# A change to a kernel

A Trainium2 kernel in Tile. Each change is traced through the code before it is run; then its result is given, and at the end why.

## The inputs

From the reference program:

~~~python
D_MODEL = 2048
BATCH = 1
SEQ = 1024
DEPTH = 1
N_MIXERS = 4
MIX_WIDTH = D_MODEL
RMS_EPS = 1e-6
NEG_INF = -1e30
S5_GROUP = 16
S5_GROUPS = MIX_WIDTH // S5_GROUP
S5_STATE = 64
S5_DT_MIN = 1e-3
S5_DT_MAX = 1e-1
DIFF_HEADS = 16
DIFF_HEAD_DIM = MIX_WIDTH // (2 * DIFF_HEADS)
Q_BLOCK = 128
MOBA_HEADS = 16
MOBA_HEAD_DIM = MIX_WIDTH // MOBA_HEADS
MOBA_BLOCK = 256
MOBA_TOPK = 3
MOBA_Q_CHUNK = 16
SWA_Q_HEADS = 32
SWA_KV_HEADS = 4
SWA_HEAD_DIM = MIX_WIDTH // SWA_Q_HEADS
SWA_WINDOW = 128
kernel_name = 'hybrid_s5_diff_moba_swa_trunk'
_drawn_inputs = setup_inputs
def setup_inputs(seed: int = 0) -> dict:
    key = jax.random.key(seed)
    ks = jax.random.split(key, 32)
    f32 = jnp.float32
    d, e = D_MODEL, MIX_WIDTH
    n_a, n_b, n_c, n_d = (_n_layers_of(0), _n_layers_of(1), _n_layers_of(2), _n_layers_of(3))
    g, p, c = S5_GROUPS, S5_STATE, S5_GROUP
    def nrm(k, shape, scale):
        return jax.random.normal(k, shape, f32) * scale
    swa_cols = SWA_Q_HEADS * SWA_HEAD_DIM + 2 * SWA_KV_HEADS * SWA_HEAD_DIM + e
    n_idx = jnp.arange(p, dtype=f32)
    return {
        'x': nrm(ks[0], (BATCH, SEQ, d), 1.0),
        'pre_norm': 1.0 + nrm(ks[1], (DEPTH, d), 0.02),
        'post_norm': 1.0 + nrm(ks[2], (DEPTH, d), 0.02),
        's5_w_in': nrm(ks[3], (n_a, d, 2 * e), d ** -0.5),
        's5_a_re': -0.5 + nrm(ks[4], (n_a, g, p), 0.01),
        's5_a_im': math.pi * n_idx + nrm(ks[5], (n_a, g, p), 0.01),
        's5_log_dt': jax.random.uniform(ks[6], (n_a, g), f32, math.log(S5_DT_MIN), math.log(S5_DT_MAX)),
        's5_b_re': nrm(ks[7], (n_a, g, p, c), (2 * c) ** -0.5),
        's5_b_im': nrm(ks[8], (n_a, g, p, c), (2 * c) ** -0.5),
        's5_c_re': nrm(ks[9], (n_a, g, c, p), 0.5),
        's5_c_im': nrm(ks[10], (n_a, g, c, p), 0.5),
        's5_d': nrm(ks[11], (n_a, e), 1.0),
        's5_w_glu': nrm(ks[12], (n_a, e, e), e ** -0.5),
        's5_b_glu': nrm(ks[13], (n_a, e), 0.01),
        's5_w_out': nrm(ks[14], (n_a, e, d), e ** -0.5),
        'diff_w_in': nrm(ks[15], (n_b, d, 4 * e), d ** -0.5),
        'diff_lq1': nrm(ks[16], (n_b, DIFF_HEAD_DIM), 0.1),
        'diff_lk1': nrm(ks[17], (n_b, DIFF_HEAD_DIM), 0.1),
        'diff_lq2': nrm(ks[18], (n_b, DIFF_HEAD_DIM), 0.1),
        'diff_lk2': nrm(ks[19], (n_b, DIFF_HEAD_DIM), 0.1),
        'diff_subln': 1.0 + nrm(ks[20], (n_b, 2 * DIFF_HEAD_DIM), 0.02),
        'diff_w_out': nrm(ks[21], (n_b, e, d), e ** -0.5),
        'moba_w_in': nrm(ks[22], (n_c, d, 4 * e), d ** -0.5),
        'moba_w_out': nrm(ks[23], (n_c, e, d), e ** -0.5),
        'swa_w_in': nrm(ks[24], (n_d, d, swa_cols), d ** -0.5),
        'swa_sinks': nrm(ks[25], (n_d, SWA_Q_HEADS), 0.5),
        'swa_w_out': nrm(ks[26], (n_d, e, d), e ** -0.5),
    }
def setup_inputs(seed=0):
    import zlib
    import numpy as np
    out = dict(_drawn_inputs(seed))
    spreads = {}
    factors = {'post_norm': 3.904, 's5_a_re': 8.0, 's5_b_glu': 8.0}
    for name, (base, spread) in spreads.items():
        noise = np.random.default_rng([zlib.crc32(name.encode()), seed]).standard_normal(out[name].shape)
        drawn = base * np.exp(spread * noise) if base else spread * noise
        out[name] = jnp.asarray(drawn.astype(out[name].dtype))
    for name, factor in factors.items():
        out[name] = (out[name] * factor).astype(out[name].dtype)
    return out
~~~

## The kernel

This version passes the check below.

~~~python
import math
from collections import deque
from contextlib import ExitStack
import concourse.bass as bass
import concourse.tile as tile
from concourse import mybir
from concourse._compat import with_exitstack
F32 = mybir.dt.float32
F32R = mybir.dt.float32r
I32 = mybir.dt.int32
AF = mybir.ActivationFunctionType
OP = mybir.AluOpType
AX = mybir.AxisListType
EPS = 1e-6
NS = 8
NK = 128
GC = 16
NP = 64
MAGIC = 1.5 * 2.0 ** 23
def _poly(op, v, out, z, coefs):
    op(v.tensor_scalar, out, z, coefs[0], coefs[1], op0=OP.mult, op1=OP.add)
    for c in coefs[2:]:
        op(v.tensor_tensor, out, out, z, op=OP.mult)
        op(v.tensor_scalar, out, out, c, None, op0=OP.add)
def _exp(op, v, pool, out, x, shape):
    xc = pool.tile(shape, F32, name="ex_x")
    n = pool.tile(shape, F32, name="ex_n")
    r = pool.tile(shape, F32, name="ex_r")
    p = pool.tile(shape, F32, name="ex_p")
    e = pool.tile(shape, I32, name="ex_e")
    op(v.tensor_scalar, xc, x, -87.0, 88.0, op0=OP.max, op1=OP.min)
    op(v.tensor_scalar, n, xc, 1.44269504088896341, MAGIC, op0=OP.mult, op1=OP.add)
    op(v.tensor_scalar, n, n, -MAGIC, None, op0=OP.add)
    op(v.scalar_tensor_tensor, r, n, -0.693359375, xc, op0=OP.mult, op1=OP.add)
    op(v.scalar_tensor_tensor, r, n, 2.12194440e-4, r, op0=OP.mult, op1=OP.add)
    _poly(op, v, p, r, [1.9875691500e-4, 1.3981999507e-3, 8.3334519073e-3, 4.1665795894e-2,
                        1.6666665459e-1, 5.0000001201e-1])
    op(v.tensor_tensor, p, p, r, op=OP.mult)
    op(v.tensor_tensor, p, p, r, op=OP.mult)
    op(v.tensor_tensor, p, p, r, op=OP.add)
    op(v.tensor_scalar, p, p, 1.0, None, op0=OP.add)
    op(v.tensor_scalar, e, n, 127.0, 2.0 ** 23, op0=OP.add, op1=OP.mult)
    op(v.tensor_tensor, out, p, e.bitcast(F32), op=OP.mult)
def _rsqrt(nc, pool, dst, var, tag, n=1):
    v = nc.vector
    r = pool.tile([128, n], F32, name=tag + "_r")
    t = pool.tile([128, n], F32, name=tag + "_t")
    nc.scalar.activation(r, var, AF.Sqrt)
    v.reciprocal(r, r)
    v.tensor_tensor(t, r, r, op=OP.mult)
    v.tensor_tensor(t, t, var, op=OP.mult)
    v.tensor_scalar(t, t, -0.5, 1.5, op0=OP.mult, op1=OP.add)
    v.tensor_tensor(dst, r, t, op=OP.mult)
@with_exitstack
def s5_trunk_kernel(ctx: ExitStack, tc: tile.TileContext, x, pre_norm, post_norm, w_in, a_re, a_im,
                    log_dt, b_re, b_im, c_re, c_im, d_skip, w_glu, b_glu, w_out, out):
    nc = tc.nc
    v, act, pe = nc.vector, nc.scalar, nc.tensor
    D = x.shape[2]
    KT = D // 128
    G = D // GC
    HB = G // 4
    E2 = 2 * D
    x, out = x[0], out[0]
    w_in, w_glu, w_out = w_in[0], w_glu[0], w_out[0]
    consts = ctx.enter_context(tc.tile_pool(name="consts", bufs=1))
    actp = ctx.enter_context(tc.tile_pool(name="acts", bufs=4 * KT))
    wp = ctx.enter_context(tc.tile_pool(name="weights", bufs=3))
    ev = ctx.enter_context(tc.tile_pool(name="evac", bufs=3))
    ps = ctx.enter_context(tc.tile_pool(name="psum", bufs=4, space=bass.MemoryType.PSUM))
    dram = ctx.enter_context(tc.tile_pool(name="scratch", bufs=1, space=bass.MemoryType.DRAM))
    ctx.enter_context(tc.manual_schedule())
    def bank(tag):
        return ps.tile([128, 512], F32, tag=tag, name="ps_" + tag)
    pieces = []
    units = [(0, (0,)), (1, (0,)), (0, (1,)), (1, (1,))] + [(t, (0, 1)) for t in range(2, 2 * KT)]
    for t, _ in units:
        for k0 in range(0, KT, 4):
            pieces.append(("in", t, k0))
    for half in range(2):
        for n in range(D // 512):
            for kt in range(KT):
                pieces.append(("glu", n, kt))
        for n in range(D // 512):
            for kt in range(KT):
                pieces.append(("out", n, kt))
    last = len(pieces) - KT
    raw_t, hi_t, lo_t = {}, {}, {}
    def rows_cg(w, kt, c0):
        n = w.shape[1]
        return bass.AP(tensor=w.tensor, offset=w.offset + kt * 128 * n + c0,
                       ap=[[n, GC], [GC * n, 8], [1, 512]])
    def load_piece(i, ahead=False):
        if i >= len(pieces) or i >= last and not ahead:
            return
        kind, a, b = pieces[i]
        r = wp.tile([128, 512], F32, name="w_raw") if i < last else ev.tile([128, 512], F32, name="ev")
        raw_t[i] = r
        if kind == "in":
            src = w_in[b * 128:(b + 4) * 128, a * 128:(a + 1) * 128].rearrange("(k p) n -> p k n", p=128)
            nc.sync.dma_start(r.rearrange("p (k n) -> p k n", k=4), src)
        else:
            nc.sync.dma_start(r, rows_cg(w_glu if kind == "glu" else w_out, b, a * 512))
    def split_piece(i):
        if i >= len(pieces) or i not in raw_t:
            return
        r = raw_t.pop(i)
        if i >= last:
            h, l = actp.tile([128, 512], F32R, name="act"), actp.tile([128, 512], F32R, name="act")
        else:
            h, l = wp.tile([128, 512], F32R, name="w_hi"), wp.tile([128, 512], F32R, name="w_lo")
        if pieces[i][0] == "out":
            rv, hv, lv = r, h, l
        else:
            rv = r.rearrange("p (j g c) -> p j c g", j=4, c=GC)
            hv = h.rearrange("p (j c g) -> p j c g", j=4, c=GC)
            lv = l.rearrange("p (j c g) -> p j c g", j=4, c=GC)
        act.activation(hv, rv, AF.Copy)
        v.tensor_tensor(lv, rv, hv.bitcast(F32), op=OP.subtract)
        hi_t[i], lo_t[i] = h, l
    ident = consts.tile([128, 128], F32)
    kio = consts.tile([128, 128], F32)
    cmask = consts.tile([128, GC], F32)
    sgn = consts.tile([128, 1], F32)
    hpi = consts.tile([128, 1], F32)
    nc.gpsimd.iota(kio, pattern=[[1, 128]], base=0, channel_multiplier=-1,
                   allow_small_or_imprecise_dtypes=True)
    v.tensor_scalar(ident, kio, 0.0, None, op0=OP.is_equal)
    nc.gpsimd.iota(kio, pattern=[[1, 128]], base=0, channel_multiplier=0,
                   allow_small_or_imprecise_dtypes=True)
    v.tensor_tensor(cmask, ident[:, 0:16], ident[:, 32:48], op=OP.add)
    v.tensor_tensor(cmask, cmask, ident[:, 64:80], op=OP.add)
    v.tensor_tensor(cmask, cmask, ident[:, 96:112], op=OP.add)
    v.memset(sgn[0:64], 1.0)
    v.memset(sgn[64:128], -1.0)
    v.memset(hpi, math.pi / 2)
    gain = consts.tile([128, KT], F32)
    bhalf = consts.tile([128, KT], F32)
    dcol = consts.tile([128, HB], F32)
    tab2 = consts.tile([128, 3, G // 2], F32)
    tab_d = dram.tile([128, HB, 264], F32, name="tab_d")
    pw_d = dram.tile([8, G, 2, NP], F32, name="pw_d")
    bb_d = dram.tile([GC, G, 2, NP], F32, name="bb_d")
    u_d = [dram.tile([NS, GC, 8, NK], F32, name=f"u_d{t}") for t in range(KT)]
    g_d = [dram.tile([NS, GC, 8, NK], F32, name=f"g_d{t}") for t in range(KT)]
    z_d = [dram.tile([2, 128, 512], F32, name=f"z_d{t}") for t in range(KT)]
    NHP = 3
    hp_d = [dram.tile([128, 2, 128], F32, name=f"hp_d{i}") for i in range(NHP)]
    xk = x.rearrange("(k s) d -> s k d", s=NS)
    NQ = KT // 4
    p0 = ExitStack()
    keep = p0.enter_context(tc.tile_pool(name="keep", bufs=1))
    p0s = ExitStack()
    sm = p0s.enter_context(tc.tile_pool(name="small", bufs=1))
    ldt = sm.tile([G, 1], F32, name="ldt")
    lr = sm.tile([G, NP], F32, name="lr")
    li = sm.tile([G, NP], F32, name="li")
    gtmp = sm.tile([2 * KT, 128], F32, name="gtmp")
    dtmp = sm.tile([HB, 4, 32], F32, name="dtmp")
    rstd = sm.tile([128, NS], F32, name="rstd")
    var = sm.tile([128, NS], F32, name="var")
    ssq = sm.tile([128, NS, NQ], F32, name="ssq")
    act.activation(rstd[:, 0:1], hpi, AF.Sqrt)
    nc.gpsimd.dma_start(gtmp[:KT], pre_norm[0].rearrange("(k p) -> k p", p=128))
    nc.gpsimd.dma_start(gtmp[KT:], b_glu[0].rearrange("(k p) -> k p", p=128))
    v.memset(dtmp, 0.0)
    nc.gpsimd.dma_start(dtmp[:, :, :GC], d_skip[0].rearrange("(h j c) -> h j c", j=4, c=GC))
    hT = {}
    dg = {}
    xa = {}
    for s in range(4):
        for c in range(NQ):
            t = actp.tile([128, 512], F32, name="act")
            nc.sync.dma_start(t, xk[s][:, c * 512:(c + 1) * 512])
            xa[s, c] = t
    load_piece(0)
    for t, src in ((ldt, log_dt.rearrange("a g -> g a")), (lr, a_re[0]), (li, a_im[0])):
        nc.sync.dma_start(t, src)
    load_piece(1)
    load_piece(2)
    for half in range(2):
        for kt in range(KT):
            hT[kt, half] = (actp.tile([128, 512], F32R, name="act"), actp.tile([128, 512], F32R, name="act"))
    p0x = ExitStack()
    xp = p0x.enter_context(tc.tile_pool(name="xload", bufs=4))
    def load_x(s):
        t = xp.tile([128, D], F32, name="x_t")
        nc.sync.dma_start(t, xk[s])
        for c in range(NQ):
            xa[s, c] = t[:, c * 512:(c + 1) * 512]
    sqa = ev.tile([128, 512], F32, name="ev_t", bufs=2)
    sqv = ev.tile([128, 512], F32, name="ev")
    def sq_x(s, c):
        if c % 2 == 0:
            act.activation(sqa, xa[s, c], AF.Square, accum_out=ssq[:, s, c:c + 1])
        else:
            v.scalar_tensor_tensor(sqv, xa[s, c], 1.0, xa[s, c], op0=OP.mult, op1=OP.mult,
                                   accum_out=ssq[:, s, c:c + 1])
    def rstd_x(s0, n):
        c = slice(s0, s0 + n)
        v.tensor_reduce(var[:, c], ssq[:, c], axis=AX.X, op=OP.add)
        v.tensor_scalar(var[:, c], var[:, c], 1.0 / D, EPS, op0=OP.mult, op1=OP.add)
        _rsqrt(nc, sm, rstd[:, c], var[:, c], "xr%d" % n, n)
        for s in range(s0, s0 + n):
            dg[s] = xp.tile([128, 128], F32, name="dg%d" % (s % 4), bufs=1)
            v.tensor_scalar(dg[s], ident, rstd[:, s:s + 1], None, op0=OP.mult)
    def trans_x(half, kt, bk=None, js=(0, 1, 2, 3)):
        if kt >= KT:
            return
        pb = bank("s") if bk is None else bk
        c, o = divmod(kt * 128, 512)
        for j in js:
            pe.matmul(pb[:, j * 128:(j + 1) * 128], lhsT=xa[4 * half + j, c][:, o:o + 128], rhs=dg[4 * half + j],
                      start=True, stop=True)
        if js[-1] < 3:
            return pb
        h, l = hT[kt, half]
        act.activation(h, pb, AF.Copy, scale=gain[:, kt:kt + 1])
        v.scalar_tensor_tensor(l, pb, gain[:, kt:kt + 1], h.bitcast(F32), op0=OP.mult, op1=OP.subtract)
    ops = deque()
    def fill(n):
        for _ in range(n):
            if ops:
                ops.popleft()()
    def chain(lst):
        def op(f, *a, **k):
            lst.append(lambda: f(*a, **k))
        return op
    def small(name):
        return sm.tile([G, NP], F32, name=name)
    def merge(a, b):
        while a or b:
            for q in (a, b):
                if q:
                    ops.append(q.popleft())
    op = chain(ops)
    dt = sm.tile([G, 1], F32, name="dt")
    _exp(op, v, sm, dt, ldt, [G, 1])
    mag, th, lrdt = small("mag"), small("th"), small("lrdt")
    op(v.tensor_scalar, th, li, dt, None, op0=OP.mult)
    op(v.tensor_scalar, lrdt, lr, dt, None, op0=OP.mult)
    qa, qb = deque(), deque()
    _exp(chain(qa), v, sm, mag, lrdt, [G, NP])
    op = chain(qb)
    n_, r_, z_ = small("n_"), small("r_"), small("z_")
    op(v.tensor_scalar, n_, th, 2.0 / math.pi, MAGIC, op0=OP.mult, op1=OP.add)
    op(v.tensor_scalar, n_, n_, -MAGIC, None, op0=OP.add)
    op(v.scalar_tensor_tensor, r_, n_, -1.5703125, th, op0=OP.mult, op1=OP.add)
    op(v.scalar_tensor_tensor, r_, n_, -4.837512969970703125e-4, r_, op0=OP.mult, op1=OP.add)
    op(v.scalar_tensor_tensor, r_, n_, -7.54978995489188e-8, r_, op0=OP.mult, op1=OP.add)
    op(v.tensor_tensor, z_, r_, r_, op=OP.mult)
    sn, cs = small("sn"), keep.tile([G, NP], F32, name="cs")
    _poly(op, v, sn, z_, [-1.9515295891e-4, 8.3321608736e-3, -1.6666654611e-1])
    op(v.tensor_tensor, sn, sn, z_, op=OP.mult)
    op(v.tensor_tensor, sn, sn, r_, op=OP.mult)
    op(v.tensor_tensor, sn, sn, r_, op=OP.add)
    merge(qa, qb)
    op = chain(qa)
    _poly(op, v, cs, z_, [2.443315711809948e-5, -1.388731625493765e-3, 4.166664568298827e-2])
    op(v.tensor_tensor, cs, cs, z_, op=OP.mult)
    op(v.tensor_scalar, cs, cs, -0.5, None, op0=OP.add)
    op(v.tensor_tensor, cs, cs, z_, op=OP.mult)
    op(v.tensor_scalar, cs, cs, 1.0, None, op0=OP.add)
    op = chain(qb)
    m_, am, cq, sq_ = small("m_"), small("am"), small("cq"), keep.tile([G, NP], F32, name="sq_")
    op(v.tensor_scalar, m_, n_, 0.25, MAGIC, op0=OP.mult, op1=OP.add)
    op(v.tensor_scalar, m_, m_, -MAGIC, None, op0=OP.add)
    op(v.scalar_tensor_tensor, m_, m_, -4.0, n_, op0=OP.mult, op1=OP.add)
    op(v.tensor_scalar, am, m_, -1.0, None, op0=OP.mult)
    op(v.tensor_tensor, am, am, m_, op=OP.max)
    op(v.tensor_scalar, cq, am, -1.0, 1.0, op0=OP.mult, op1=OP.add)
    op(v.tensor_scalar, sq_, am, -1.0, 2.0, op0=OP.mult, op1=OP.add)
    op(v.tensor_tensor, sq_, sq_, m_, op=OP.mult)
    merge(qa, qb)
    pw = keep.tile([G, 9, 2, NP], F32, name="pw")
    pr, pi = pw[:, :, 0], pw[:, :, 1]
    ta = sm.tile([G, 4, NP], F32, name="ta")
    tb = sm.tile([G, 4, NP], F32, name="tb")
    ab_r, ab_i = pr[:, 1], pi[:, 1]
    op = chain(ops)
    op(v.tensor_tensor, ta[:, 0], cs, cq, op=OP.mult)
    op(v.tensor_tensor, tb[:, 0], sn, sq_, op=OP.mult)
    op(v.tensor_tensor, ta[:, 1], sn, cq, op=OP.mult)
    op(v.tensor_tensor, tb[:, 1], cs, sq_, op=OP.mult)
    op(v.tensor_tensor, ta[:, 0], ta[:, 0], tb[:, 0], op=OP.subtract)
    op(v.tensor_tensor, ta[:, 1], ta[:, 1], tb[:, 1], op=OP.add)
    op(v.tensor_tensor, ab_r, ta[:, 0], mag, op=OP.mult)
    op(v.tensor_tensor, ab_i, ta[:, 1], mag, op=OP.mult)
    op = chain(qa)
    den, fr, fi, am1, t3, t4 = z_, sq_, cs, cq, lrdt, th
    op(v.tensor_tensor, den, lr, lr, op=OP.mult)
    op(v.tensor_tensor, t4, li, li, op=OP.mult)
    op(v.tensor_scalar, am1, ab_r, -1.0, None, op0=OP.add)
    op(v.tensor_tensor, den, den, t4, op=OP.add)
    op(v.tensor_tensor, t3, am1, lr, op=OP.mult)
    op(v.tensor_tensor, t4, ab_i, li, op=OP.mult)
    op(v.reciprocal, den, den)
    op(v.tensor_tensor, t3, t3, t4, op=OP.add)
    op(v.tensor_tensor, t4, am1, li, op=OP.mult)
    op(v.tensor_tensor, fr, t3, den, op=OP.mult)
    op(v.tensor_tensor, t3, ab_i, lr, op=OP.mult)
    op(v.tensor_tensor, t3, t3, t4, op=OP.subtract)
    op(v.tensor_tensor, fi, t3, den, op=OP.mult)
    ch = keep.tile([G, 3, NP], F32, name="ch")
    tau = sn
    op(v.tensor_tensor, am, mag, mag, op=OP.mult)
    op(v.tensor_scalar, tau, r_, 4.0 / math.pi, None, op0=OP.mult)
    op(v.tensor_tensor, am, am, am, op=OP.mult)
    op(v.tensor_scalar, m_, tau, MAGIC, -MAGIC, op0=OP.add, op1=OP.add)
    op(v.tensor_tensor, ch[:, 0], am, am, op=OP.mult)
    op(v.tensor_tensor, tau, tau, m_, op=OP.subtract)
    op(v.tensor_scalar, ch[:, 1], tau, 96.0, -96.0, op0=OP.add, op1=OP.add)
    op(v.tensor_tensor, ch[:, 2], tau, ch[:, 1], op=OP.subtract)
    op = chain(qb)
    op(v.memset, pr[:, 0], 1.0)
    op(v.memset, pi[:, 0], 0.0)
    for lo_, n in ((1, 1), (2, 2), (4, 4)):
        sa = slice(1, 1 + n)
        so = slice(1 + lo_, 1 + lo_ + n)
        br = pr[:, lo_:lo_ + 1].to_broadcast([G, n, NP])
        bi = pi[:, lo_:lo_ + 1].to_broadcast([G, n, NP])
        op(v.tensor_tensor, ta[:, :n], pr[:, sa], br, op=OP.mult)
        op(v.tensor_tensor, tb[:, :n], pi[:, sa], bi, op=OP.mult)
        op(v.tensor_tensor, pr[:, so], ta[:, :n], tb[:, :n], op=OP.subtract)
        op(v.tensor_tensor, ta[:, :n], pr[:, sa], bi, op=OP.mult)
        op(v.tensor_tensor, tb[:, :n], pi[:, sa], br, op=OP.mult)
        op(v.tensor_tensor, pi[:, so], ta[:, :n], tb[:, :n], op=OP.add)
    merge(qb, qa)
    def vec_gain():
        pb = bank("s")
        pe.transpose(pb[:, :2 * KT], gtmp, ident[:2 * KT, :2 * KT])
        v.tensor_copy(gain, pb[:, :KT])
    def vec_rest():
        bperm = sm.tile([2 * KT, 128], F32, name="bperm")
        v.tensor_copy(bperm.rearrange("k (c g) -> k c g", c=GC), gtmp.rearrange("k (g c) -> k c g", c=GC))
        pb = bank("s")
        pe.transpose(pb[:, :2 * KT], bperm, ident[:2 * KT, :2 * KT])
        v.tensor_scalar(bhalf, pb[:, KT:2 * KT], 0.5, None, op0=OP.mult)
        pb = bank("s")
        pe.transpose(pb[:, :HB], dtmp.rearrange("h j c -> h (j c)"), ident[:HB, :HB])
        v.tensor_copy(dcol, pb[:, :HB])
    x_done = []
    def prep():
        while ops:
            fill(3)
            yield
        while not x_done:
            yield
        vec_rest()
        p0x.close()
        p0s.close()
        p1 = ExitStack()
        big = p1.enter_context(tc.tile_pool(name="prep", bufs=1))
        craw = big.tile([G, GC, 2, NP], F32, name="tabA")
        brw = big.tile([G, 2, NP, GC], F32, name="tabB")
        nc.gpsimd.dma_start(craw[:, :, 0], c_re[0])
        nc.gpsimd.dma_start(craw[:, :, 1], c_im[0])
        nc.gpsimd.dma_start(brw[:, 0], b_re[0])
        nc.gpsimd.dma_start(brw[:, 1], b_im[0])
        nc.gpsimd.dma_start(pw_d.rearrange("t g f p -> g t (f p)"), pw[:, :8].rearrange("g t f p -> g t (f p)"))
        yield
        pb = bank("s")
        for i in range(3):
            pe.transpose(pb[:NP, i * G:(i + 1) * G], ch[:, i], ident[:G, :G])
        pv = pb[:NP, :3 * G].rearrange("p (i q a) -> p i q a", i=3, a=2)
        v.tensor_copy(tab2[:NP], pv[:, :, :, 0])
        v.tensor_copy(tab2[NP:], pv[:, :, :, 1])
        yield
        pst = big.tile([128, HB, 2, 4, 9], F32, name="st3")
        for f, p in enumerate((pr, pi)):
            po = pst[:, :, f].rearrange("p h g t -> p t h g")
            for t0 in range(0, 9, 4):
                nt = min(4, 9 - t0)
                pb = bank("s")
                for j in range(nt):
                    pe.transpose(pb[:NP, j * G:(j + 1) * G], p[:, t0 + j], ident[:G, :G])
                pv = pb[:NP, :nt * G].rearrange("p (t h g) -> p t h g", t=nt, g=4)
                act.activation(po[:NP, t0:t0 + nt], pv, AF.Copy)
                v.tensor_copy(po[NP:, t0:t0 + nt], pv)
                yield
        nc.gpsimd.dma_start(tab_d[:, :, 192:264], pst.rearrange("p h f g t -> p h (f g t)"))
        def transposed(src, st, scale):
            o = st.rearrange("p h g c -> p c h g")
            for c0 in range(0, GC, 4):
                pb = bank("s")
                for j in range(4):
                    pe.transpose(pb[:, j * G:(j + 1) * G], src(c0 + j), ident[:G, :G])
                pv = pb[:, :4 * G].rearrange("p (c h g) -> p c h g", c=4, g=4)
                act.activation(o[:, c0:c0 + 4], pv, AF.Copy, scale=scale)
                yield pv, slice(c0, c0 + 4)
        st = big.tile([128, HB, 2, 4, GC], F32, name="st12")
        o2 = st[:, :, 1].rearrange("p h g c -> p c h g")
        for pv, c in transposed(lambda c: craw[:, c].rearrange("g a p -> g (a p)"), st[:, :, 0], sgn):
            v.tensor_scalar(o2[0:64, c], pv[64:128], -1.0, None, op0=OP.mult)
            v.tensor_scalar(o2[64:128, c], pv[0:64], -1.0, None, op0=OP.mult)
            yield
        nc.gpsimd.dma_start(tab_d[:, :, 0:128], st.rearrange("p h f g c -> p h (f g c)"))
        bb = big.tile([G, GC, 2, NP], F32, name="tabA")
        bsw = brw.rearrange("g a p c -> g a c p")
        frb = fr[:, None, :].to_broadcast([G, 8, NP])
        fib = fi[:, None, :].to_broadcast([G, 8, NP])
        for c0 in (0, 8):
            sl = slice(c0, c0 + 8)
            for o, a, b, op in ((0, 0, 1, OP.subtract), (1, 1, 0, OP.add)):
                t1 = ev.tile([128, 512], F32, name="ev_t", bufs=2).rearrange("g (c p) -> g c p", c=8)[:G]
                t2 = ev.tile([128, 512], F32, name="ev").rearrange("g (c p) -> g c p", c=8)[:G]
                v.tensor_tensor(t1, bsw[:, a, sl], frb, op=OP.mult)
                v.tensor_tensor(t2, bsw[:, b, sl], fib, op=OP.mult)
                yield
                v.tensor_tensor(bb[:, sl, o], t1, t2, op=op)
                yield
        nc.gpsimd.dma_start(bb_d.rearrange("c g f p -> g c (f p)"), bb.rearrange("g c a p -> g c (a p)"))
        st = big.tile([128, HB, 4, GC], F32, name="st3")
        yield
        yield
        for _ in transposed(lambda c: bb[:, c].rearrange("g a p -> g (a p)"), st, 1.0):
            yield
        nc.gpsimd.dma_start(tab_d[:, :, 128:192], st.rearrange("p h g c -> p h (g c)"))
        zpad = ev.tile([128, 128], F32, name="ev_t", bufs=2)
        v.memset(zpad, 0.0)
        for i in range(NHP):
            nc.gpsimd.dma_start(hp_d[i][:, 0], zpad)
        p1.close()
        p0.close()
        yield
    s5s = ExitStack()
    s5 = None
    S_b = []
    def s5_begin():
        nonlocal s5
        s5 = s5s.enter_context(tc.tile_pool(name="s5", bufs=1))
        t = s5.tile([128, 4, NK], F32, name="S")
        v.memset(t, 0.0)
        S_b.append(t)
    C0 = math.sqrt(2.0 / math.pi)
    rot = [128, 2, 2, NK]
    def s5_steps(h):
        st = {}
        blk, o = divmod(h, 2)
        def tab():
            st["t"] = s5.tile([128, 264], F32, name="tab", bufs=2)
            nc.sync.dma_start(st["t"], tab_d[:, h])
        def tab_in():
            n = G * 2 * NP
            st["P"] = s5.tile([128, 4, 2, NP], F32, name="pw")
            st["B"] = s5.tile([128, 4, 2, NP], F32, name="bb")
            a = pw_d[0, 4 * h]
            nc.sync.dma_start(st["P"].rearrange("p g f n -> p (g f n)"),
                              bass.AP(tensor=a.tensor, offset=a.offset, ap=[[n, 8], [0, GC], [1, 512]]))
            a = bb_d[0, 4 * h]
            nc.sync.dma_start(st["B"].rearrange("p g f n -> p (g f n)"),
                              bass.AP(tensor=a.tensor, offset=a.offset, ap=[[0, 8], [n, GC], [1, 512]]))
        def out_coef(part):
            t = st["t"]
            def cf(i):
                return t[:, 192 + 36 * i:228 + 36 * i].rearrange("p (g t) -> p g t", g=4)[:, :, :, None] \
                    .to_broadcast([128, 4, 9, GC])
            def fld(f):
                return t[:, 64 * f:64 * f + 64].rearrange("p (g c) -> p g c", g=4)[:, :, None, :] \
                    .to_broadcast([128, 4, 9, GC])
            if part == 0:
                st["Q"] = s5.tile([128, 4, 9, GC], F32, name="Q", bufs=2)
                v.tensor_tensor(st["Q"], cf(0), fld(0), op=OP.mult)
            elif part == 1:
                st["tmp"] = s5.tile([128, 4, 9, GC], F32, name="otmp")
                v.tensor_tensor(st["tmp"], cf(1), fld(1), op=OP.mult)
            else:
                v.tensor_tensor(st["Q"], st["Q"], st["tmp"], op=OP.add)
        def in_coef(part):
            P, B = st["P"], st["B"]
            shp = [128, 4, 2, NP]
            if part == 0:
                st["wa"] = s5.tile(shp, F32, name="rotcb")
                v.tensor_tensor(st["wa"], P[:, :, 0:1].to_broadcast(shp), B, op=OP.mult)
            elif part == 1:
                st["wb"] = s5.tile(shp, F32, name="rotsb")
                v.tensor_tensor(st["wb"], P[:, :, 1:2].to_broadcast(shp), B, op=OP.mult)
            else:
                W = st["W1"] = s5.tile([128, 4, 2, NP], F32, name="W1", bufs=2)
                v.tensor_tensor(W[:, :, 0], st["wa"][:, :, 0], st["wb"][:, :, 1], op=OP.subtract)
                v.tensor_tensor(W[:, :, 1], st["wa"][:, :, 1], st["wb"][:, :, 0], op=OP.add)
        def phase(i):
            if i == 0:
                st["w"] = s5.tile([128, 2, NK], F32, name="ph_w")
                st["m"] = s5.tile([128, 2, NK], F32, name="ph_m")
            w, m = st["w"], st["m"]
            if i < 2:
                q = 2 * h + i
                f1 = tab2[:, 1, q:q + 1]
                v.tensor_scalar(m[:, i], kio, f1, MAGIC, op0=OP.mult, op1=OP.add)
                v.tensor_scalar(m[:, i], m[:, i], -MAGIC, None, op0=OP.add)
                v.scalar_tensor_tensor(w[:, i], kio, f1, m[:, i], op0=OP.mult, op1=OP.subtract)
                v.scalar_tensor_tensor(w[:, i], kio, tab2[:, 2, q:q + 1], w[:, i], op0=OP.mult, op1=OP.add)
            else:
                v.tensor_scalar(m, w, -0.25, -0.25, op0=OP.is_lt, op1=OP.add)
                v.tensor_tensor(m, m, w, op=OP.add)
        def sincos():
            w, m = st["w"], st["m"]
            c = s5.tile([128, 2, NK], F32, name="cos", bufs=2)
            s = s5.tile([128, 2, NK], F32, name="sin", bufs=2)
            act.activation(w, w, AF.Abs)
            act.activation(m, m, AF.Abs)
            act.activation(c, w, AF.Sin, bias=hpi, scale=-2.0 * math.pi)
            act.activation(s, m, AF.Sin, bias=hpi, scale=-2.0 * math.pi)
            st["cb"] = c[:, None].to_broadcast(rot)
            st["sb"] = s[:, None].to_broadcast(rot)
        def build():
            pb = st["Hp"] = bank("s")
            for g in range(4):
                pe.matmul(pb[32 * g:32 * g + 32, :128], lhsT=st["t"][:, 128 + 16 * g:128 + 16 * g + 32],
                          rhs=st["Q"][:, g, :8].rearrange("p t c -> p (t c)"), start=True, stop=True,
                          tile_position=(0, 32 * g))
        def evac():
            hs = st["hs"] = s5.tile([128, 128], F32, name="H")
            act.activation(hs[:, GC:], st["Hp"][:, GC:128], AF.Copy)
            v.scalar_tensor_tensor(hs[:, :GC], cmask, dcol[:, h:h + 1], st["Hp"][:, :GC], op0=OP.mult, op1=OP.add)
            hp = hp_d[h % NHP]
            nc.gpsimd.dma_start(hp[:, 1], hs)
            t = st["T"] = s5.tile([128, 4, 128], F32, name="T", bufs=2)
            for g in range(4):
                a = hp[32 * g:32 * g + GC].rearrange("c a b -> c (a b)")
                nc.gpsimd.dma_start(t[:, g], bass.AP(tensor=a.tensor, offset=a.offset + 16,
                                                     ap=[[16, 8], [256, 16], [1, 128]]))
        def load_u():
            st["U"] = s5.tile([128, 4, NK], F32, name="U", bufs=2)
            nc.sync.dma_start(st["U"], u_d[blk].rearrange("s c g k -> (s c) g k")[:, 4 * o:4 * o + 4])
        def chunk_in():
            pb = bank("s")
            pv = st["pv"] = pb.rearrange("p (h i k) -> p h i k", h=2, i=2)
            for hh in range(2):
                for i in range(2):
                    for par in range(2):
                        pe.matmul(pv[64 * par:64 * par + 64, hh, i],
                                  lhsT=st["W1"][:, 2 * i + par, hh],
                                  rhs=st["U"][:, 2 * i + par], start=True, stop=True, tile_position=(0, 64 * par))
        def times(src, which):
            st["A" if which == "cb" else "B"] = s5.tile(rot, F32, name="rot" + which)
            v.tensor_tensor(st["A" if which == "cb" else "B"], st[src], st[which], op=OP.mult)
        def unrot():
            V = st["V"] = s5.tile(rot, F32, name="rotV")
            v.tensor_tensor(V[:, 0], st["A"][:, 0], st["B"][:, 1], op=OP.add)
            v.tensor_tensor(V[:, 1], st["A"][:, 1], st["B"][:, 0], op=OP.subtract)
        def scan():
            X = st["X"] = s5.tile(rot, F32, name="rotX")
            for i in range(2):
                r8 = tab2[:, 0, 2 * h + i:2 * h + i + 1].to_broadcast([128, NK])
                for hh in range(2):
                    v.tensor_tensor_scan(X[:, hh, i], r8, st["V"][:, hh, i], 0.0, op0=OP.mult, op1=OP.add)
        def state(par):
            S = S_b[0].rearrange("p (i a) k -> p a i k", a=2)
            n = NK - 1
            sl = slice(64 * par, 64 * par + 64)
            A, B = st["A"], st["B"]
            v.tensor_tensor(S[0:64, par, :, 1:], A[sl, 0, :, :n], B[sl, 1, :, :n], op=OP.subtract)
            v.tensor_tensor(S[64:128, par, :, 1:], A[sl, 1, :, :n], B[sl, 0, :, :n], op=OP.add)
        def output():
            pb = st["y"] = bank("s")
            py = pb.rearrange("p (g k) -> p g k", g=4)
            for g in range(4):
                pe.matmul(py[:, g], lhsT=st["T"][:, g], rhs=st["U"][:, g], start=True, stop=False)
                pe.matmul(py[:, g], lhsT=st["Q"][:, g, 1:].rearrange("p t c -> p (t c)"), rhs=S_b[0][:, g],
                          start=False, stop=True)
        def gelu(i):
            y = st["y"]
            if i == 0:
                t = st["gt"] = s5.tile([128, 512], F32, name="gel_t")
                act.activation(t, y, AF.Square)
                act.activation(t, t, AF.Copy, scale=C0 * 0.044715, bias=C0)
            elif i == 1:
                v.tensor_tensor(st["gt"], st["gt"], y, op=OP.mult)
            elif i == 2:
                act.activation(st["gt"], st["gt"], AF.Tanh)
            else:
                g = s5.tile([128, 512], F32, name="gel_g", bufs=2)
                v.scalar_tensor_tensor(g, st["gt"], 1.0, y, op0=OP.add, op1=OP.mult)
                nc.gpsimd.dma_start(g_d[blk].rearrange("s c g k -> (s c) g k")[:, 4 * o:4 * o + 4],
                                    g.rearrange("p (g k) -> p g k", g=4))
        return [(0, tab, ()), (1, tab_in, ()), (8, in_coef, (0,)), (9, in_coef, (1,)), (10, in_coef, (2,)),
                (12, phase, (0,)), (13, phase, (1,)), (14, phase, (2,)),
                (15, out_coef, (0,)), (16, out_coef, (1,)), (17, out_coef, (2,)), (18, sincos, ()),
                (22, build, ()), (26, evac, ()), (34, load_u, ()), (44, chunk_in, ()),
                (48, times, ("pv", "cb")), (49, times, ("pv", "sb")), (50, unrot, ()), (51, scan, ()),
                (52, times, ("X", "cb")), (53, times, ("X", "sb")), (54, state, (0,)), (55, state, (1,)),
                (62, output, ()), (65, gelu, (0,)), (67, gelu, (1,)), (68, gelu, (2,)), (70, gelu, (3,))]
    TICK = 26
    thunks = {}
    def at(slot, f, *a):
        thunks.setdefault(slot, []).append((f, a))
    def plan(start):
        at(start, s5_begin)
        for h in range(HB):
            for off, f, a in s5_steps(h):
                at(start + TICK * h + off, f, *a)
    slot = [0]
    bg = [prep()]
    def advance(n):
        for _ in range(n):
            if bg[0] is not None and slot[0] >= BG0:
                if next(bg[0], 0) == 0:
                    bg[0] = None
                    plan(slot[0] + 14)
            for f, a in thunks.pop(slot[0], []):
                f(*a)
            slot[0] += 1
    def flush():
        while bg[0] is not None or thunks:
            advance(1)
    BG0 = KT
    PI = [0]
    LA, SA = 3, 2
    def begin_piece():
        i = PI[0]
        PI[0] += 1
        load_piece(i + LA)
        split_piece(i + SA)
        return hi_t.pop(i), lo_t.pop(i)
    gact = {}
    def load_g(half, kt, pool=ev):
        r = pool.tile([128, 512], F32, name="ev")
        q = nc.sync if half == 0 else nc.gpsimd
        q.dma_start(r.rearrange("p (s k) -> p s k", s=4),
                    g_d[kt].rearrange("s c g k -> (c g) s k")[:, 4 * half:4 * half + 4])
        return r
    def split_g(half, kt, r):
        h, l = actp.tile([128, 512], F32R, name="act"), actp.tile([128, 512], F32R, name="act")
        act.activation(h, r, AF.Copy)
        v.tensor_tensor(l, r, h.bitcast(F32), op=OP.subtract)
        gact[kt, half] = (h, l)
    pending = deque()
    evw = {}
    def evac_unit(t, h, p, i):
        if t < KT:
            o = ev.tile([128, 4, NK], F32, name="ev")
            act.activation(o[:, ::-1], p.rearrange("p (s k) -> p s k", s=4), AF.Copy)
            dst = u_d[t].rearrange("s c g k -> (c g) s k")[:, 4 * (1 - h):4 * (1 - h) + 4]
            nc.sync.dma_start(dst, o)
        elif i == 0:
            w = evw[h] = ev.tile([128, 512], F32, name="ev_t", bufs=2)
            act.activation(w, p, AF.Tanh, scale=0.5)
        else:
            o = ev.tile([128, 512], F32, name="ev")
            v.scalar_tensor_tensor(o, evw[h], 1.0, p, op0=OP.add, op1=OP.mult)
            (nc.sync if t < 2 * KT - 2 else nc.gpsimd).dma_start(z_d[t - KT][h], o)
    for s in range(2):
        for c in range(NQ):
            sq_x(s, c)
    rstd_x(0, 2)
    vec_gain()
    NE = min(7, KT)
    pp0 = {0: bank("d")}
    first = [trans_x(0, k, None if k < 4 else bank("d"), (0, 1)) for k in range(NE)]
    for s in (2, 3):
        for c in range(NQ):
            sq_x(s, c)
        rstd_x(s, 1)
        if s == 3:
            split_piece(0)
        for k in range(NE):
            trans_x(0, k, first[k], (s,))
    split_piece(1)
    hooks = {}
    def hook(ui, kt, f, *a):
        hooks.setdefault((ui, kt), []).append((f, a))
    for i in range(4 * NQ):
        hook(0, i * KT // (4 * NQ), sq_x, 4 + i // NQ, i % NQ)
    hook(1, 0, rstd_x, 4, 4)
    for k in range(4):
        hook(1, KT - 4 + k, trans_x, 1, k)
    xload = {0: (4,), 1: (5,), 2: (6,), 3: (7,)} if KT == 16 else {0: (4, 5, 6, 7)}
    for ui, (t, halves) in enumerate(units):
        pp = {h: bank("d") for h in halves} if ui else pp0
        lastz = ui == len(units) - 1
        for k0 in range(0, KT, 4):
            i = PI[0]
            wh, wl = begin_piece()
            for s in xload.get(i, ()):
                load_x(s)
            for j in range(4):
                kt = k0 + j
                js = slice(j * 128, (j + 1) * 128)
                tg = [(pp[h], hT[kt, h][0], hT[kt, h][1]) for h in halves]
                for o, xh, xl in tg:
                    pe.matmul(o, lhsT=wh[:, js], rhs=xh, start=kt == 0, stop=False)
                for o, xh, xl in tg:
                    pe.matmul(o, lhsT=wh[:, js], rhs=xl, start=False, stop=False)
                for o, xh, xl in tg:
                    pe.matmul(o, lhsT=wl[:, js], rhs=xh, start=False, stop=kt == KT - 1)
                if ui == 0:
                    trans_x(0, kt + NE)
                if ui == 2:
                    trans_x(1, kt + 4)
                for f, a in hooks.get((ui, kt), ()):
                    f(*a)
                if ui == 2 and kt == KT - 1:
                    x_done.append(1)
                advance(len(halves))
                for _ in range(len(halves)):
                    if pending and pending[0][0] <= slot[0]:
                        evac_unit(*pending.popleft()[1])
                if lastz:
                    split_g(0, kt, graw[kt])
        for i in range(1 if t < KT else 2):
            for h in pp:
                pending.append((slot[0] + 4 + 2 * i, (t, h, pp[h], i)))
        if KT < 16 or lastz:
            while pending:
                evac_unit(*pending.popleft()[1])
        if ui == len(units) - 2:
            flush()
            s5s.close()
            fin = ctx.enter_context(tc.tile_pool(name="fin", bufs=1))
            pgain = fin.tile([128, D], F32, name="pgain")
            nc.gpsimd.dma_start(pgain, bass.AP(tensor=post_norm.tensor, offset=post_norm.offset, ap=[[0, 128], [1, D]]))
            gp = ExitStack()
            gpool = gp.enter_context(tc.tile_pool(name="graw", bufs=KT))
            graw = [load_g(0, kt, gpool) for kt in range(KT)]
    gp.close()
    NC = D // 512
    ok = out.rearrange("(k s) d -> s k d", s=NS)
    front, back = deque(), deque()
    groups = [0]
    def step(kt):
        if front:
            front.popleft()()
        elif back:
            back.popleft()()
    def ahead(n, load, use):
        got = {}
        def item(i):
            if i < n:
                got[i] = load(i)
            if i >= 2:
                use(i - 2, got.pop(i - 2))
        for i in range(n + 2):
            back.append(lambda i=i: item(i))
    def banks():
        groups[0] += 1
        return [bank("ds"[groups[0] % 2]) for _ in range(4)]
    def load_z(half, m, zt):
        zt[m] = fin.tile([128, 512], F32, name="zl", bufs=2)
        nc.gpsimd.dma_start(zt[m], z_d[m][half])
    def glu_evac(half, m, p, yact, zt):
        st = []
        def gate():
            z = zt[m]
            q = ev.tile([128, 512], F32, name="ev_t", bufs=2)
            st.append(q)
            f = fin.tile([128, 512], F32, name="gf")
            act.activation(q, p, AF.Tanh, scale=0.25, bias=bhalf[:, m:m + 1])
            gh, gl = gact[m, half]
            v.tensor_tensor(f, gh.bitcast(F32), gl.bitcast(F32), op=OP.add)
            v.scalar_tensor_tensor(q, q, 1.0, z, op0=OP.add, op1=OP.mult)
            if m % 4 < 2:
                load_z(half, m + 2, zt)
            v.tensor_tensor(q, q, f, op=OP.mult)
        def split():
            q = st[0]
            h, l = actp.tile([128, 512], F32R, name="act"), actp.tile([128, 512], F32R, name="act")
            act.activation(h, q, AF.Copy)
            v.tensor_tensor(l, q, h.bitcast(F32), op=OP.subtract)
            yact[m] = (h, l)
        return [gate, split]
    def out_evac(n, s, p, Y, ysum):
        cs_ = slice(n * 512, (n + 1) * 512)
        j = ev.tile([128, 512], F32, name="ev_t", bufs=2)
        act.activation(j, p, AF.Square, accum_out=ysum[:, s, n:n + 1])
        v.tensor_tensor(Y[:, s, cs_], p, pgain[:, cs_], op=OP.mult)
    def out_scale(s0, n, ysum, yr):
        sl = slice(s0, s0 + n)
        yv = fin.tile([128, n], F32, name="yv%d" % n)
        v.tensor_reduce(yv, ysum[:, sl], axis=AX.X, op=OP.add)
        v.tensor_scalar(yv, yv, 1.0 / (64.0 * D), EPS, op0=OP.mult, op1=OP.add)
        _rsqrt(nc, fin, yr[:, sl], yv, "yr%d" % n, n)
        v.tensor_scalar(yr[:, sl], yr[:, sl], 0.125, None, op0=OP.mult)
    def out_x(half, s, n):
        xr = ev.tile([128, 512], F32, name="ev") if n % 2 or half == 0 else fin.tile([128, 512], F32, name="zl", bufs=2)
        (nc.gpsimd if half == 0 else nc.sync).dma_start(xr, xk[4 * half + s][:, n * 512:(n + 1) * 512])
        return xr
    def out_final(half, s, n, Y, yr, xr):
        cs_ = slice(n * 512, (n + 1) * 512)
        v.scalar_tensor_tensor(Y[:, s, cs_], Y[:, s, cs_], yr[:, s:s + 1], xr, op0=OP.mult, op1=OP.add)
        (nc.gpsimd if half == 0 else act).dma_start(ok[4 * half + s][:, cs_], Y[:, s, cs_])
    for half in range(2):
        yact = {}
        for n in range(NC):
            pp = banks()
            zt = {}
            for kt in range(KT):
                wh, wl = begin_piece()
                gh, gl = gact[kt, half]
                for j in range(4):
                    js = slice(j * 128, (j + 1) * 128)
                    pe.matmul(pp[j], lhsT=wh[:, js], rhs=gh, start=kt == 0, stop=False)
                    pe.matmul(pp[j], lhsT=wh[:, js], rhs=gl, start=False, stop=False)
                    pe.matmul(pp[j], lhsT=wl[:, js], rhs=gh, start=False, stop=kt == KT - 1)
                step(kt)
                if kt >= KT - 2:
                    load_z(half, 4 * n + kt - (KT - 2), zt)
            for j in range(4):
                front.extend(glu_evac(half, 4 * n + j, pp[j], yact, zt))
        if KT < 8:
            while front:
                front.popleft()()
        if half == 0:
            ahead(KT, lambda kt: load_g(1, kt), lambda kt, r: split_g(1, kt, r))
        ysum = fin.tile([128, 4, NC], F32, name="ysum", bufs=2)
        yr = fin.tile([128, 4], F32, name="yr", bufs=2)
        if half == 0:
            finY = ctx.enter_context(tc.tile_pool(name="finY", bufs=1))
        Y = finY.tile([128, 4, D], F32, name="Y")
        for n in range(NC):
            pp = banks()
            if half == 1 and n == NC - 1:
                break
            for kt in range(KT):
                wh, wl = begin_piece()
                yh, yl = yact[kt]
                if half == 1 and n == NC - 2:
                    load_piece(last + kt, True)
                    split_piece(last + kt - 2)
                for s in range(4):
                    ss = slice(s * 128, (s + 1) * 128)
                    pe.matmul(pp[s], lhsT=yh[:, ss], rhs=wh, start=kt == 0, stop=False)
                    pe.matmul(pp[s], lhsT=yh[:, ss], rhs=wl, start=False, stop=False)
                    pe.matmul(pp[s], lhsT=yl[:, ss], rhs=wh, start=False, stop=kt == KT - 1)
                step(kt)
            for s in range(4):
                front.append(lambda n=n, s=s, p=pp[s], Y=Y, ys=ysum: out_evac(n, s, p, Y, ys))
        if half == 0:
            back.append(lambda ys=ysum, yr=yr: out_scale(0, 4, ys, yr))
            ahead(4 * NC, lambda i: out_x(0, i // NC, i % NC),
                  lambda i, xr, Y=Y, yr=yr: out_final(0, i // NC, i % NC, Y, yr, xr))
    n = NC - 1
    ws = []
    for s in range(4):
        ss = slice(s * 128, (s + 1) * 128)
        xr = {}
        for kt in range(KT):
            if s == 0:
                if NC == 1:
                    load_piece(last + kt, True)
                split_piece(last + kt + min(2, KT - 1 - kt) if NC > 1 else last + kt)
                ws.append((hi_t.pop(last + kt), lo_t.pop(last + kt)))
            wh, wl = ws[kt]
            yh, yl = yact[kt]
            pe.matmul(pp[s], lhsT=yh[:, ss], rhs=wh, start=kt == 0, stop=False)
            pe.matmul(pp[s], lhsT=yh[:, ss], rhs=wl, start=False, stop=False)
            pe.matmul(pp[s], lhsT=yl[:, ss], rhs=wh, start=False, stop=kt == KT - 1)
            step(kt)
            if kt == KT // 2:
                for c in range(NC):
                    xr[c] = out_x(1, s, c)
        while front:
            front.popleft()()
        out_evac(n, s, pp[s], Y, ysum)
        out_scale(s, 1, ysum, yr)
        for c in range(NC):
            out_final(1, s, c, Y, yr, xr[c])
_INS = ['x', 'pre_norm', 'post_norm', 's5_w_in', 's5_a_re', 's5_a_im', 's5_log_dt', 's5_b_re', 's5_b_im',
        's5_c_re', 's5_c_im', 's5_d', 's5_w_glu', 's5_b_glu', 's5_w_out']
def kernel(**inputs):
    import numpy as np
    import concourse.bacc as bacc
    from concourse.bass_utils import run_bass_kernel_spmd
    nc = bacc.Bacc("TRN2", target_bir_lowering=False, num_devices=1)
    arrays, args = {}, []
    for name in _INS:
        a = np.ascontiguousarray(inputs[name])
        arrays[f"in_{name}_dram"] = a
        args.append(nc.dram_tensor(f"in_{name}_dram", a.shape, mybir.dt.from_np(a.dtype), kind="ExternalInput").ap())
    shape = tuple(inputs['x'].shape)
    args.append(nc.dram_tensor("out_0_dram", shape, F32, kind="ExternalOutput").ap())
    with tile.TileContext(nc) as tc:
        s5_trunk_kernel(tc, *args)
    r = run_bass_kernel_spmd(nc, [arrays], core_ids=[0])
    return r.results[0]["out_0_dram"]
~~~

## The check

Each version is built for the chip and then run in the instruction-level simulator with its race detector on. The run must end, and the outputs must be finite and agree with the reference within bounds. A version can fail by a data race, a semaphore race, a deadlock, NaN or inf, wrong values, a read of memory that it has not written, or a refusal by the build. The simulator fills memory that was never written with NaN and refuses most reads of bytes that still belong to an earlier tile. Tile gives a tile its slot at its first write; tiles of one tag take their slots in the order in which the code first writes them, while other ready work may be reordered; a deadlock over slots is found when the kernel is built. The race detector takes semaphore waits and drains, with what follows from them, as order. Queue order serves between TensorE's matmuls and transposes, except in the row-tile case below; on another engine it does not order a compute instruction's write after an earlier compute instruction's read, whatever the distance. It also counts as data races, when nothing orders them, two engines on one PSUM bank and 32-partition quadrant, reads included; two matmuls from different row tiles of one tiling mode into one bank and quadrant; and two Pool instructions in which different Q7 cores both read or both write the same 16 partitions, the cores being counted from each operand's start partition. A wait on an engine's compute instruction covers its earlier compute instructions. Most reads of SBUF or PSUM bytes last written under another tensor's name are refused, padding included.

## Change 1, to the kernel above

~~~diff
--- before.py
+++ after.py
@@ -641,15 +641,10 @@
             o = ev.tile([128, 512], F32, name="ev")
             v.scalar_tensor_tensor(o, evw[h], 1.0, p, op0=OP.add, op1=OP.mult)
             (nc.sync if t < 2 * KT - 2 else nc.gpsimd).dma_start(z_d[t - KT][h], o)
-    for s in range(2):
-        for c in range(NQ):
-            sq_x(s, c)
-    rstd_x(0, 2)
-    vec_gain()
     NE = min(7, KT)
     pp0 = {0: bank("d")}
-    first = [trans_x(0, k, None if k < 4 else bank("d"), (0, 1)) for k in range(NE)]
-    for s in (2, 3):
+    first = [bank("s" if k < 4 else "d") for k in range(NE)]
+    for s in range(4):
         for c in range(NQ):
             sq_x(s, c)
         rstd_x(s, 1)
@@ -661,6 +656,7 @@
     hooks = {}
     def hook(ui, kt, f, *a):
         hooks.setdefault((ui, kt), []).append((f, a))
+    vec_gain()
     for i in range(4 * NQ):
         hook(0, i * KT // (4 * NQ), sq_x, 4 + i // NQ, i % NQ)
     hook(1, 0, rstd_x, 4, 4)
~~~

### Trace

1. The diff, in order.
   - Hunk 1a removes the leading `sq_x` calls for s = 0 and 1, `rstd_x(0, 2)` and `vec_gain()`. This touches `ssq`, `var`, `rstd`, `dg0`, `dg1`, the `xr2` temporaries, one "s" bank and `gain`.
   - Hunk 1b makes `first` a list of seven bare banks, four tagged "s" and three tagged "d". Previously `trans_x` was called with js (0, 1) there.
   - Hunk 1c lets the loop run over s = 0..3, with `rstd_x(s, 1)` each time.
   - Hunk 2 places `vec_gain()` after the loop, after `split_piece(1)` and the definition of `hook`.

2. Statistics. Trip s=0: `sq_x(0, c)` for c = 0..3 writes all four entries of `ssq[:, 0, :]`. `rstd_x(0, 1)` reduces `ssq[:, 0:1]` into `var[:, 0:1]`, then `_rsqrt` writes `rstd[:, 0:1]` using `xr1_r` and `xr1_t`, shape [128, 1]. Trips 1 to 3 do the same with their own columns. Is any column read before it is written? No: each trip reads only column s, which its own `sq_x` calls have just filled. The `xr1` tags have bufs=1 and one [128, 1] shape throughout, and each trip's last use precedes the next trip's first write in the code, so the slot is released in time.

3. Diagonals. `dg[s] = xp.tile(..., name="dg%d" % (s % 4), bufs=1)` gives dg0..dg3 one tag each in this loop. Each is written by `v.tensor_scalar(dg[s], ident, ...)` before `trans_x(0, k, first[k], (s,))` takes it as rhs. `ident` is built much earlier. This place closes on those lines.

4. Banks. "s" and "d" have four slots each, eight banks in all. `pp0` plus `first[4..6]` make four "d" tiles; `first[0..3]` make four "s" tiles. Does a bare `bank()` call hold anything? A slot comes with the first write, so the seven banks are taken at s=0 in the order k = 0..6. `pp0` is first written later, by the unit's matmuls, and a fourth "d" slot remains for it. Nothing waits here.

5. PSUM contents. In trip s, bank k gets columns s·128 to s·128+127 from a matmul with `start=True, stop=True`. Each later start clears the bank's written-bits but not its data, as the Trainium skill states on its PSUM page, and no later matmul accumulates into those columns. After s=3 all 512 columns hold good values.

6. The evacuation. For s = 0, 1, 2, `if js[-1] < 3: return pb` leaves `trans_x` early. For s=3 it goes on: `act.activation(h, pb, AF.Copy, scale=gain[:, kt:kt + 1])`, then `v.scalar_tensor_tensor(l, pb, gain[:, kt:kt + 1], ...)`. So trip s=3 reads `gain` columns 0..6, for k = 0..6. Question: who has written `gain` by then?

7. Writers of `gain`: it is declared by `consts.tile([128, KT], F32)`, and its only writer is `v.tensor_copy(gain, pb[:, :KT])` inside `vec_gain`. `vec_gain` has one call, now after the loop. Before it come `split_piece(0)` and `split_piece(1)`, which write weight tiles only, and `prep()` is not advanced until the units' loop, so neither writes `gain`. The old text called `vec_gain()` before any `trans_x`; that call is the removed one.

8. Could scheduling put the write first? Dependencies are taken from the code's order: the seven reads precede the write, so the write is ordered behind them as write-after-read. `tc.manual_schedule()` is also entered. The first access to the tile is therefore a read, of a tile that has no first write behind it. If those bytes are simply fetched they are the NaN fill, and hT[0..6, 0] would carry it into every product of the first half.

9. Remaining place: `vec_gain` at its new position needs a fifth "s" bank. `first[0]` is released after its `act` and `v` reads, which come earlier in the code, so the slot is obtainable. `gtmp` is loaded by an earlier Pool DMA into rows that are all covered. Later callers, such as `trans_x(0, kt + NE)`, do see a written `gain`.

10. Weighing: the statistics, diagonals, banks and accumulation close. The one fault is `gain[:, 0:1]` to `gain[:, 6:7]`, read at s=3 ahead of the sole `tensor_copy` that fills it. It holds on every schedule that respects the code's order. NaN downstream would only be its consequence, so the forecast is a read of memory never written, met first at `trans_x(0, 0, first[0], (3,))`.

Verdict before the run: it reads memory that it has not written, or goes out of bounds (chance of passing: 2 in 100).

### Result

The version read memory that it had not written, or went out of bounds.

~~~text
RuntimeError: Attempt to read data for sbuf tensor gain_88 (id: 11) accessed memory that's uninitialized
~~~

## Trying a fix

Steps 6 to 8 and 10 found this fault: `gain_88` is the `gain` tile whose first access is the scale read at s=3. The repair must write it before then; before the loop, because all four "s" banks are held from s=0 through s=3.

~~~diff
--- before.py
+++ after.py
@@ -642,4 +642,5 @@
             v.scalar_tensor_tensor(o, evw[h], 1.0, p, op0=OP.add, op1=OP.mult)
             (nc.sync if t < 2 * KT - 2 else nc.gpsimd).dma_start(z_d[t - KT][h], o)
+    vec_gain()
     NE = min(7, KT)
     pp0 = {0: bank("d")}
@@ -657,5 +658,4 @@
     def hook(ui, kt, f, *a):
         hooks.setdefault((ui, kt), []).append((f, a))
-    vec_gain()
     for i in range(4 * NQ):
         hook(0, i * KT // (4 * NQ), sq_x, 4 + i // NQ, i % NQ)
~~~

`gain` is now written by its `tensor_copy` before every `trans_x`. The transpose takes one "s" bank, released after that copy, so `first[0]` to `first[3]` can still fill the four slots; three "d" banks plus `pp0` make four. `gtmp` and `ident` are written earlier. The one-row-group trips with the `xr1` temporaries stay as changed and already have the form used for s = 2 and 3. No second fault is apparent behind the first. Chance of passing: 95 in 100.

The patched version passed the check.

The patched version passed; it was not run on a chip. The run bears out that `gain` lacked an earlier write, and the patch cures that. Given up is the late place of `vec_gain()`: its copy now precedes even the squares. "before the loop" is too narrow: by the code, trip 0 ahead of its `trans_x` calls would serve too (not run). The passing run keeps hunks 1b and 1c, and hunk 1a except that `vec_gain()` again comes before the loop.

## Why change 1 failed

The deciding rule is the check's: bytes that an `activation` reads as its scale before any write are refused. Tile takes its dependencies from the code's order, so a sole writer placed behind its readers can only follow them. Before the change, the `vec_gain()` call ahead of `first` protected these reads. By the code a chip would be harmed too (not run): leftover bytes instead of `pre_norm` would scale hT[0..6, 0].

The trace in hindsight. The forecast was right, and by the real cause. Steps 6 to 8 decided it, and the patched version, with the writer ahead of the reads, passed.

Step 8 miscounts: "the seven reads precede the write". Two instructions read `gain` for each of seven k, so fourteen reads precede it. Step 9 says `gtmp` is "loaded by an earlier Pool DMA"; there are two, into `gtmp[:KT]` and `gtmp[KT:]`. Counted by matmul, step 8's "every product of the first half" is too wide: only those with kt 0 to 6 read hT[0..6, 0], though every sum over kt takes them in. None of these touches the finding.

The NaN spread in steps 8 and 10 was not seen, since the read itself was refused. The trace named no second fault, and the pass shows none behind the first.

To carry over. When a change moves a call that fills a small constant tile, list every reader of that tile, including those inside helpers behind an early return, and check that the sole writer still comes before the first one in the code.
